# A change to a kernel

A Trainium2 kernel in Tile for eight cores. Each change is traced through the code before it is run; then its result is given, and at the end why.

## The inputs

From the reference program:

~~~python
D_MODEL = 1024
BATCH = 1
SEQ = 2048
DEPTH = 1
DEC_BATCH = 1
DEC_SEQ = 1024
PAST_LEN = 128
CONV_WIDTH = 512
CONV_KERNEL = 31
N_HEADS = 4
HEAD_DIM = 64
V_DIM = 2 * HEAD_DIM
ATTN_WIDTH = N_HEADS * V_DIM
QK_WIDTH = N_HEADS * 2 * HEAD_DIM
ROPE_THETA = 10000.0
Q_BLOCK = 128
ALPHA = (2.0 * DEPTH) ** 0.25
BETA = (8.0 * DEPTH) ** -0.25
LN_EPS = 1e-5
SPLIT_SIZES = (CONV_WIDTH, CONV_WIDTH, CONV_WIDTH,
               QK_WIDTH, QK_WIDTH, ATTN_WIDTH,
               ATTN_WIDTH,
               D_MODEL, D_MODEL)
IN_WIDTH = sum(SPLIT_SIZES)
SPLIT_POINTS = tuple(int(v) for v in np.cumsum(SPLIT_SIZES)[:-1])
kernel_name = "hybrid_conformer_diffattn_encoder"
_first_inputs = setup_float32
_narrow_inputs = setup_float32
~~~

The reference program's inputs, by name, type and shape, before any split over the cores:

~~~text
x_prompt: bfloat16 [1, 2048, 1024]
x_sample: bfloat16 [1, 1024, 1024]
w_in: bfloat16 [1, 1024, 5632]
b_in: bfloat16 [1, 5632]
conv_dw: bfloat16 [1, 31, 512]
conv_dw_b: bfloat16 [1, 512]
conv_ln_g: bfloat16 [1, 512]
conv_ln_b: bfloat16 [1, 512]
w_conv_proj: bfloat16 [1, 512, 1024]
b_conv_proj: bfloat16 [1, 1024]
lam_q1: bfloat16 [1, 64]
lam_k1: bfloat16 [1, 64]
lam_q2: bfloat16 [1, 64]
lam_k2: bfloat16 [1, 64]
subln_g: bfloat16 [1, 128]
w_attn_o: bfloat16 [1, 512, 1024]
w_out: bfloat16 [1, 1024, 1024]
b_out: bfloat16 [1, 1024]
ln_g: bfloat16 [1, 1024]
ln_b: bfloat16 [1, 1024]
~~~

## The kernel

This version passes the check below. Parts that the changes do not touch are left out, as marked.

~~~python
import ml_dtypes
import numpy as np
import concourse.bass as bass
from concourse import mybir
from concourse.libnrt import PhysicalAddress, get_dma_mask_from_physical
from concourse.libnrt_rust import logical_to_physical_core_id
BF = mybir.dt.bfloat16
F32 = mybir.dt.float32
I32 = mybir.dt.int32
AF = mybir.ActivationFunctionType
ALU = mybir.AluOpType
X = mybir.AxisListType.X
NC = 8
SEQ, DSEQ, D = 2048, 1024, 1024
SP, SS = SEQ // NC, DSEQ // NC
T = SP + SS
HALO = 15
TH = T + 4 * HALO
TAPS = 31
CW = SP + 2 * HALO + SS + 2 * HALO
CN = CW - 2 * HALO
ALPHA = 2.0 ** 0.25
LAM_INIT = 0.2
EPS = 1e-5
OSC = 2.0 ** -20
OCLAMP = 3.0e19 * OSC
SSQ_MAX = 3.4028234663852886e38 * OSC * OSC
GROUPS = [list(range(8))]
C_GA, C_GB, C_CG, C_Q, C_K, C_V, C_AG, C_MC, C_MA = 0, 512, 1024, 1536, 2048, 2560, 3072, 3584, 4608
B_DWB, B_LNG, B_LNB, B_CP, B_SUB = 44, 48, 52, 56, 64
KS = 4 * SS
V1 = 4 * 129
VP = 2 * V1 + 4
ARMS = 512
SAFE = 64.0 * 60.0 * 60.0
def input_shard_spec():
    return {}
def _tables():
    bf = ml_dtypes.bfloat16
    inv = 1.0 / np.power(10000.0, np.arange(0, 64, 2, dtype=np.float32) / 64.0)
    inv128 = np.tile(inv, 4)
# ... lines 42 to 66 left out
def kernel(tc, ins, outs):
# ... lines 68 to 71 left out
    pid = nc.sync.partition_id()
    w_in = ins["w_in"][0]
    import contextlib
    with contextlib.ExitStack() as st:
        st.enter_context(tc.manual_schedule())
        def sbp(name, bufs=1):
            return st.enter_context(tc.sbuf_pool(name=name, bufs=bufs))
        cp = sbp("cp")
        wp = sbp("wp", 4)
        ep = sbp("ep", 4)
        tp = sbp("tp", 2)
        sp_ = sbp("small", 4)
        pg = st.enter_context(tc.psum_pool(name="pg", bufs=2))
        pss = st.enter_context(tc.psum_pool(name="pss", bufs=2))
        pso = st.enter_context(tc.psum_pool(name="pso", bufs=2))
        mode = [0, "gosgos"]
        def gt(dt=F32, n=512):
            k = mode[1][mode[0] % len(mode[1])]
            mode[0] += 1
            if k == "o":
                return pso.tile([128, n], dt, name="o")
            if k == "s":
                w = pss.tile([128, 2 * n], dt, name="s")
                return w[:, 0:n]
            return pg.tile([128, n], dt, name="g")
        xp, xs = ins["x_prompt"][0], ins["x_sample"][0]
        cst = cp.tile([128, 4, 128], BF, name="cst")
        nc.scalar.dma_start(out=cst[:], in_=cst_d[:])
        ident, perm, bones, omean = cst[:, 0, :], cst[:, 1, :], cst[:, 2, :], cst[:, 3, :]
        def wload(c0, q=None, parts=1):
            t = wp.tile([128, 8, 512], BF, name="w")
            src = w_in[:, c0:c0 + 512].rearrange("(a p) f -> p a f", p=128)
            n = 512 // parts
            for i in range(parts):
                (q or nc.sync).dma_start(out=t[:, :, i * n:(i + 1) * n], in_=src[:, :, i * n:(i + 1) * n])
            return t
        w_gb = wp.tile([128, 8, 512], BF, name="w")
        gsrc = w_in[:, C_GB:C_GB + 512].rearrange("(a p) f -> p a f", p=128)
        xn = cp.tile([128, 3, D], BF, name="xn")
        xh = ep.tile([128, D], BF, name="e")
# ... lines 112 to 121 left out
        brow = cp.tile([128, 128], BF, name="brow")
        nc.vector.memset(brow[:], 0.0)
        def rowload(r0, ap, n):
            nc.gpsimd.dma_start(out=brow[r0:r0 + n, :], in_=ap.rearrange("(n p) -> n p", p=128))
# ... lines 126 to 131 left out
        cdw = cp.tile([TAPS, 512], BF, name="cdw")
        nc.gpsimd.dma_start(out=cdw[:], in_=ins["conv_dw"][0])
        w_ga = wload(C_GA)
        tab = cp.tile([128, 2 * T + 64], BF, name="tab")
# ... lines 136 to 139 left out
        bcst = cp.tile([128, 512 + 3 * D], BF, name="bcst")
        nc.sync.dma_start(out=bcst[:, 0:512], in_=ins["b_in"][0, C_V:C_V + 512].partition_broadcast(128))
        lamv = cp.tile([128, 4, 64], BF, name="lamv")
        for i, n in enumerate(("lam_q1", "lam_k1", "lam_q2", "lam_k2")):
            nc.sync.dma_start(out=lamv[:, i, :], in_=ins[n][0].partition_broadcast(128))
        xT = cp.tile([128, 8, TH], BF, name="xT")
# ... lines 146 to 154 left out
        bT = cp.tile([128, 128], F32, name="bT")
        ps = gt(BF, 1024)
        nc.tensor.transpose(ps[:, 0:128], brow[:], ident)
        nc.vector.tensor_copy(bT[:], ps[:, 0:128])
        bTh = cp.tile([128, 128], F32, name="bTh")
        nc.vector.tensor_scalar(bTh[:], in0=bT[:], scalar1=0.5, scalar2=None, op0=ALU.mult)
        cw = cp.tile([128, 4, 32], F32, name="cw")
        ps = gt(BF, 1024)
# ... lines 163 to 165 left out
        agsc = cp.tile([128, 1], F32, name="agsc")
        nc.vector.tensor_scalar(agsc[:], in0=bT[:, B_SUB:B_SUB + 1], scalar1=0.5 * (1.0 - LAM_INIT), scalar2=None, op0=ALU.mult)
        agb = cp.tile([128, 4], F32, name="agb")
        nc.vector.tensor_scalar(agb[:], in0=bT[:, C_AG // 128:C_AG // 128 + 4], scalar1=agsc[:], scalar2=None, op0=ALU.mult)
        cgb = cp.tile([128, 4], F32, name="cgb")
        nc.vector.tensor_scalar(cgb[:], in0=bT[:, C_CG // 128:C_CG // 128 + 4], scalar1=0.25, scalar2=None, op0=ALU.mult)
        mhalf = cp.tile([128, 1], F32, name="mhalf")
        nc.gpsimd.memset(mhalf[:], -0.5)
        def lam_setup():
            lp = sp_.tile([128, 2, 64], F32, name="lp", bufs=1)
            nc.vector.tensor_tensor(lp[:, 0, :], lamv[:, 0, :], lamv[:, 1, :], op=ALU.mult)
            nc.vector.tensor_tensor(lp[:, 1, :], lamv[:, 2, :], lamv[:, 3, :], op=ALU.mult)
            ls = sp_.tile([128, 2], F32, name="ls")
            nc.vector.tensor_reduce(ls[:], in_=lp[:], axis=X, op=ALU.add)
            le = sp_.tile([128, 2], F32, name="le")
            nc.scalar.activation(out=le[:], in_=ls[:], func=AF.Exp)
            nlam = cp.tile([128, 2], F32, name="nlam")
# ... lines 183 to 186 left out
        def proj(wt, j, n):
            ps = gt()
            for k in range(8):
                nc.tensor.matmul(ps[:, 0:n], lhsT=wt[:, k, j * 128:(j + 1) * 128], rhs=xT[:, k, 0:n], start=k == 0, stop=k == 7)
            return ps
        def bcol(c0, j):
            return c0 // 128 + j
        u = cp.tile([128, 4, CW], BF, name="u")
        uh = cp.tile([128, 4, 60], BF, name="uh")
        def glu(a):
            ps = proj(w_gb, a, TH)
            tb = tp.tile([128, 512], F32, name="tb")
# ... lines 199 to 201 left out
            av = tp.tile([128, 512], F32, name="av")
# ... lines 203 to 209 left out
        accs = [tp.tile([128, CN], F32, name=f"acc{a}", bufs=1) for a in range(4)]
        def taps(eng, a, n=TAPS):
            acc = accs[a]
            for j in range(n):
                if j == 0:
                    eng.tensor_scalar(acc[:], in0=u[:, a, 0:CN], scalar1=cw[:, a, 0:1], scalar2=bT[:, B_DWB + a:B_DWB + a + 1], op0=ALU.mult, op1=ALU.add)
                else:
                    eng.scalar_tensor_tensor(acc[:], in0=u[:, a, j:j + CN], scalar=cw[:, a, j:j + 1], in1=acc[:], op0=ALU.mult, op1=ALU.add)
                yield
        vq = []
        def run(q, n):
            while n and q:
                g = q.pop(0)
                try:
                    next(g)
                    q.append(g)
                    n -= 1
                except StopIteration:
                    pass
        def vec(n):
            run(vq, n)
        payk = cp.tile([128, 4 * SP], BF, name="payk")
        payv = cp.tile([128, VP], BF, name="payv")
        pays = cp.tile([128, KS + V1], BF, name="pays")
        qT = cp.tile([128, 4, T], BF, name="qT")
        qst = cp.tile([128, 4], F32, name="qst")
        kP = cp.tile([128, NC, 4 * SP], BF, name="kP")
        vP = cp.tile([128, NC, VP], BF, name="vP")
        kvS = cp.tile([128, NC, KS + V1], BF, name="kvS")
# ... lines 239 to 242 left out
        def rope(wt, c0, h, dst, stat, eng):
            ps = proj(wt, h, T)
            kb = tp.tile([128, CN], BF, name="kb")
            i = bcol(c0, h)
            nc.scalar.activation(out=kb[:, 0:T], in_=ps[:, 0:T], func=AF.Identity, bias=bT[:, i:i + 1])
            t1 = tp.tile([128, CN], BF, name="t1")
# ... lines 249 to 252 left out
            t2 = tp.tile([128, CN], BF, name="t2")
# ... lines 254 to 257 left out
            sq = tp.tile([128, CN], BF, name="sq")
# ... lines 259 to 265 left out
        def vproj(t):
            ps = gt()
            for k in range(8):
                nc.tensor.matmul(ps[:], lhsT=xT[:, k, t * 128:(t + 1) * 128], rhs=w_v[:, k, :], start=k == 0, stop=k == 7)
            dst = pv3[:, t, :, 0:128] if t < 2 else ps3[:, :, 0:128]
            nc.vector.tensor_tensor(dst, ps[:].rearrange("p (h e) -> p h e", h=4), bcst[:, 0:512].rearrange("p (h e) -> p h e", h=4), op=ALU.add)
        kst = cp.tile([128, 4], F32, name="kst")
        b_out, ln_g, ln_b = (bcst[:, 512 + i * D:512 + (i + 1) * D] for i in range(3))
        nc.gpsimd.dma_start(out=b_out, in_=ins["b_out"][0].partition_broadcast(128))
        for a in range(4):
            glu(a)
            if a == 0:
                nc.vector.tensor_scalar(b_out, in0=b_out, scalar1=1.0 / ALPHA, scalar2=None, op0=ALU.mult)
                for t in range(3):
                    nc.gpsimd.tensor_tensor(xn[:, t, :], xn[:, t, :], b_out, op=ALU.add)
            else:
                vq.append(taps(nc.vector, a, TAPS))
                vec(4 if a < 3 else 2)
        w_q = wload(C_Q)
        w_cg = wload(C_CG)
# ... lines 286 to 293 left out
        with tc.collective(replica_groups=GROUPS, shared_outs=[kP[:], vP[:], kvS[:]], sems=3) as cc:
            incs = []
            def bcast(n, o, i):
                incs.append(cc.remote_dma_broadcast_einops(o[:], i[:], remote_sem=cc.sems[n], repeat="R p f -> S p R f"))
# ... lines 298 to 316 left out
            for n, o in enumerate((kP, vP, kvS)):
                cc.wait_inc(cc.sems[n], incs[n], acquire=[o[:]])
        for i, n in ((1, "ln_g"), (2, "ln_b")):
            nc.gpsimd.dma_start(out=bcst[:, 512 + i * D:512 + (i + 1) * D], in_=ins[n][0].partition_broadcast(128))
        dgs = {}
        def conv_diag(a):
            cwb = sp_.tile([128, TAPS, 1], BF, name="cwb", bufs=2)
            nc.vector.tensor_copy(cwb[:, :, 0], cw[:, a, 0:TAPS])
            dg = wp.tile([128, 4096], BF, name="w")
            dgs[a] = dg[:, 0:TAPS * 128].rearrange("p (j q) -> p j q", j=TAPS)
            nc.gpsimd.tensor_tensor(dgs[a], ident.unsqueeze(1).to_broadcast([128, TAPS, 128]), cwb[:].to_broadcast([128, TAPS, 128]), op=ALU.mult)
        def conv_pe(a):
            ps = gt()
            for j in range(TAPS):
                nc.tensor.matmul(ps[:, 0:CN], lhsT=dgs[a][:, j, :], rhs=u[:, a, j:j + CN], start=j == 0, stop=j == TAPS - 1)
            nc.scalar.activation(out=accs[a][:], in_=ps[:, 0:CN], func=AF.Identity, bias=bT[:, B_DWB + a:B_DWB + a + 1])
# ... lines 333 to 340 left out
        cg = cp.tile([128, 4, T], BF, name="cg")
        ag = cp.tile([128, 4, T], BF, name="ag")
        def gate(wt, c0, j, dst, hscale, hbias):
            ps = proj(wt, j, T)
            t = tp.tile([128, 512], F32, name="tb")
            i = bcol(c0, j)
            nc.scalar.activation(out=t[:, 0:T], in_=ps[:, 0:T], func=AF.Tanh, scale=0.5, bias=bTh[:, i:i + 1])
            hh = tp.tile([128, 512], F32, name="av")
            nc.scalar.activation(out=hh[:, 0:T], in_=ps[:, 0:T], func=AF.Identity, scale=hscale, bias=hbias)
            nc.vector.scalar_tensor_tensor(dst, in0=t[:, 0:T], scalar=1.0, in1=hh[:, 0:T], op0=ALU.add, op1=ALU.mult)
        sig = cp.tile([128, 16, T], BF, name="sig")
        oc = cp.tile([128, 3, 4, 128], F32, name="oc")
        ss = cp.tile([128, 3, 4], F32, name="ss")
        slow = cp.tile([128, 3, 4, 128], BF, name="slow")
        nc.gpsimd.memset(slow[:], 0.0)
        flagf = cp.tile([128, 1], F32, name="flagf")
        flk = []
        flagt = cp.tile([1, 1], I32, name="flagt")
        oT = cp.tile([128, 4, T], BF, name="oT")
        ones = cp.tile([1, 128], BF, name="ones")
        nc.gpsimd.memset(ones[:], 1.0)
        kP4 = kP[:].rearrange("p r (h t) -> p r h t", h=4)
        kS4 = kvS[:, :, 0:KS].rearrange("p r (h t) -> p r h t", h=4)
        vP5 = vP[:, :, 0:2 * V1].rearrange("p r (t h e) -> p r t h e", t=2, h=4)
        vS5 = kvS[:, :, KS:KS + V1].rearrange("p r (t h e) -> p r t h e", t=1, h=4)
        kmb = sp_.tile([128, 1], BF, name="kmb")
        def flag1():
            km = sp_.tile([128, 4], F32, name="km")
            nc.vector.tensor_reduce(km[:], in_=vP[:, :, 2 * V1:VP].rearrange("p r h -> p h r"), axis=X, op=ALU.max)
            nc.vector.tensor_tensor(km[:], km[:], qst[:], op=ALU.mult)
            km1 = sp_.tile([128, 1], F32, name="km1")
            nc.vector.tensor_reduce(km1[:], in_=km[:], axis=X, op=ALU.max)
            nc.vector.tensor_scalar(kmb[:], in0=km1[:], scalar1=1.02, scalar2=None, op0=ALU.mult)
        def flag2():
            psf = gt(BF, 1024)
            nc.tensor.transpose(psf[0:1, 0:128], kmb[:], ident)
            kmx = sp_.tile([1, 1], BF, name="kmx")
            nc.vector.tensor_reduce(kmx[:], in_=psf[0:1, 0:128], axis=X, op=ALU.max)
            nc.vector.tensor_scalar(flagt[:], in0=kmx[:], scalar1=SAFE, scalar2=None, op0=ALU.is_lt)
            flk.append(kmx)
        def flag3():
            psb = gt()
            nc.tensor.matmul(psb[:, 0:1], lhsT=ones[:], rhs=flk[0][:], start=True, stop=True)
            nc.vector.tensor_scalar(flagf[:], in0=psb[:, 0:1], scalar1=SAFE, scalar2=None, op0=ALU.is_lt)
        def geom(prompt):
            nq = SP if prompt else SS
            k4, v5 = (kP4, vP5) if prompt else (kS4, vS5)
            return nq, 0 if prompt else SP, k4, v5, nq // 128, 512 // nq
        def evac(o, eng):
            oe = tp.tile([128, 258], F32, name="oe")
            (nc.scalar.copy if eng else nc.vector.tensor_copy)(oe[:], o[:, 0:258])
            return oe
        def normalize(oe, t, h):
            o2 = oe[:].rearrange("p (c e) -> p c e", c=2)
            r = sp_.tile([128, 2], F32, name="r")
            nc.vector.reciprocal(r[:].rearrange("p (c o) -> p c o", o=1), o2[:, :, 128:129])
            nc.vector.tensor_tensor(r[:], r[:], nlam[:], op=ALU.mult)
            tmp = sp_.tile([128, 128], F32, name="otmp", bufs=2)
            nc.vector.tensor_scalar(tmp[:], in0=o2[:, 1, 0:128], scalar1=r[:, 1:2], scalar2=None, op0=ALU.mult)
            nc.vector.scalar_tensor_tensor(oc[:, t, h, :], in0=o2[:, 0, 0:128], scalar=r[:, 0:1], in1=tmp[:], op0=ALU.mult, op1=ALU.add)
            nc.vector.tensor_scalar(oc[:, t, h, :], in0=oc[:, t, h, :], scalar1=OCLAMP, scalar2=-OCLAMP, op0=ALU.min, op1=ALU.max)
        def fin_sq(t0, t1, h):
            for t in range(t0, t1):
                sq = sp_.tile([128, 128], F32, name="osq", bufs=2)
                nc.scalar.activation(out=sq[:], in_=oc[:, t, h, :], func=AF.Square, accum_out=ss[:, t, h:h + 1])
        fins = {}
        def fin_stat(t0, t1, h):
            n = t1 - t0
            fin = sp_.tile([128, 2], F32, name="fin")
            rr = sp_.tile([128, 2], F32, name="rr")
            nc.vector.tensor_scalar(fin[:, 0:n], in0=ss[:, t0:t1, h], scalar1=SSQ_MAX, scalar2=None, op0=ALU.is_le)
            nc.vector.tensor_scalar(rr[:, 0:n], in0=ss[:, t0:t1, h], scalar1=1.0 / 128.0, scalar2=EPS * OSC * OSC, op0=ALU.mult, op1=ALU.add)
            nc.gpsimd.tensor_tensor(rr[:, 0:n], rr[:, 0:n], mhalf[:].to_broadcast([128, n]), op=ALU.pow)
            fins[0] = (fin, rr)
        def fin_on(t0, t1, h, fast=True):
            fin, rr = fins[0]
            n = t1 - t0
            if fast:
                nc.vector.scalar_tensor_tensor(rr[:, 0:n], in0=rr[:, 0:n], scalar=flagf[:], in1=fin[:, 0:n], op0=ALU.mult, op1=ALU.mult)
                on = tp.tile([128, 2, 128], BF, name="on")
            else:
                nc.vector.tensor_tensor(rr[:, 0:n], rr[:, 0:n], fin[:, 0:n], op=ALU.mult)
                on = slow[:, t0:t1, h, :]
            for t in range(t0, t1):
                nc.gpsimd.tensor_scalar(on[:, t - t0, :], in0=oc[:, t, h, :], scalar1=rr[:, t - t0:t - t0 + 1], scalar2=None, op0=ALU.mult)
            fins[1] = on
        def fin_tr(t0, t1, h):
            on = fins[1]
            ps = gt()
            for t in range(t0, t1):
                o = ps[:, (t - t0) * 128:(t - t0 + 1) * 128]
                nc.tensor.matmul(o, lhsT=on[:, t - t0, :], rhs=ident, start=True, stop=False)
                nc.tensor.matmul(o, lhsT=slow[:, t, h, :], rhs=ident, start=False, stop=True)
            c = slice(t0 * 128, t1 * 128)
            nc.vector.tensor_tensor(oT[:, h, c], ps[:, 0:(t1 - t0) * 128], ag[:, h, c], op=ALU.mult)
        def fallback():
            flag = nc.values_load(flagt[0:1, 0:1], min_val=0, max_val=1)
            with tc.If(flag == 0):
                for prompt in (False, True):
# ... lines 440 to 443 left out
                    for h in range(4):
                        for qt in range(nqt):
                            o = pso.tile([128, 512], F32, name="o")
                            for c in range(2):
                                ch = slice(c * 64, c * 64 + 64)
                                lq = qT[ch, h, q0 + qt * 128:q0 + (qt + 1) * 128]
                                mx = sp_.tile([128, 4], F32, name="mx")
                                def scores(g):
                                    s = pg.tile([128, 512], F32, name="g")
                                    nc.tensor.matmul(s[:].rearrange("p (r t) -> p r t", r=nr), lhsT=lq, rhs=k4[ch, g * nr:(g + 1) * nr, h, :], start=True, stop=True)
                                    return s
# ... lines 455 to 457 left out
                                nm = sp_.tile([128, 1], F32, name="nm")
                                nc.vector.tensor_reduce(nm[:], in_=mx[:, 0:ng], axis=X, op=ALU.max)
                                nc.vector.tensor_scalar(nm[:], in0=nm[:], scalar1=-0.125, scalar2=None, op0=ALU.mult)
                                for g in range(ng):
                                    s = scores(g)
                                    e = ep.tile([128, 2, 512], BF, name="e")
                                    nc.scalar.activation(out=e[:, 0, :], in_=s[:], func=AF.Exp, scale=0.125, bias=nm[:])
                                    pt = pg.tile([128, 1024], BF, name="g")
# ... lines 466 to 468 left out
                                    for b in range(4):
                                        r, tt = g * nr + b // nqt, b % nqt
                                        nc.tensor.matmul(o[:, c * 129:(c + 1) * 129], lhsT=e[:, 1, b * 128:(b + 1) * 128], rhs=v5[:, r, tt, h, :], start=c == 0 and g == 0 and b == 0, stop=c == 1 and g == ng - 1 and b == 3, skip_group_check=True)
                            normalize(evac(o, 0), t0 + qt, h)
                        fin_sq(t0, t0 + nqt, h)
                        fin_stat(t0, t0 + nqt, h)
                        fin_on(t0, t0 + nqt, h, fast=False)
        conv_diag(0)
        wms = [wload(C_MC)]
# ... lines 478 to 508 left out
        qz = cp.tile([128, 4, T], BF, name="qz")
        nc.vector.tensor_scalar(qz[:], in0=qT[:], scalar1=flagf[:], scalar2=None, op0=ALU.mult)
        fallback()
        mode[1] = "g"
        mps = [None]
        def mgate_half(i):
            g = i // 2
            if i % 2 == 0:
                mps[0] = gt()
            ps = mps[0]
            for k in range(4 * (i % 2), 4 * (i % 2) + 4):
                nc.tensor.matmul(ps[:, 0:T], lhsT=wms[g // 4][:, k, (g % 4) * 128:(g % 4 + 1) * 128], rhs=xT[:, k, 0:T], start=k == 0, stop=k == 7)
            if i % 2 == 1:
                t = tp.tile([128, 512], F32, name="tb")
                c = bcol(C_MC, g)
                nc.scalar.activation(out=t[:, 0:T], in_=ps[:, 0:T], func=AF.Tanh, scale=0.5, bias=bTh[:, c:c + 1])
                nc.gpsimd.tensor_scalar(sig[:, g, :], in0=t[:, 0:T], scalar1=0.5, scalar2=0.5, op0=ALU.mult, op1=ALU.add)
        uf = u[:, :, 0:T]
        ln = {}
        def ln_copy():
            ln["cb"] = []
            for a in range(4):
                cb = tp.tile([128, CN], BF, name="t2" if a % 2 else "sq")
                nc.gpsimd.tensor_copy(cb[:], accs[a][:])
                ln["cb"].append(cb)
        def ln_mean():
            psm = gt()
            for a in range(4):
                nc.tensor.matmul(psm[:, 0:CN], lhsT=omean, rhs=ln["cb"][a][:], start=a == 0, stop=a == 3)
            mean = tp.tile([128, CN], F32, name="mean", bufs=1)
            nc.vector.tensor_copy(mean[:], psm[:, 0:CN])
            ln["mean"] = mean
            ln["sq"] = []
        def ln_sub(a):
            nc.vector.tensor_tensor(accs[a][:], accs[a][:], ln["mean"][:], op=ALU.subtract)
        def ln_sq(a):
            if True:
                sq = tp.tile([128, CN], BF, name="kb" if a % 2 else "t1")
                if a % 2:
                    nc.scalar.activation(out=sq[:], in_=accs[a][:], func=AF.Square)
                else:
                    nc.gpsimd.tensor_tensor(sq[:], accs[a][:], accs[a][:], op=ALU.mult)
                ln["sq"].append(sq)
        def ln_var():
            psv = gt()
            for s, o in enumerate((0, 128, SP + 30)):
                for a in range(4):
                    nc.tensor.matmul(psv[:, s:s + 1], lhsT=ln["sq"][a][:, o:o + 128], rhs=omean[:, 0:1], start=a == 0, stop=a == 3)
            rv = sp_.tile([128, 3], F32, name="rv")
            nc.vector.tensor_scalar(rv[:], in0=psv[:, 0:3], scalar1=EPS, scalar2=None, op0=ALU.add)
            nc.gpsimd.tensor_tensor(rv[:], rv[:], mhalf[:].to_broadcast([128, 3]), op=ALU.pow)
            ln["rv"] = rv
        def ln_diag():
            rv = ln["rv"]
            nc.vector.tensor_scalar(rv[:], in0=rv[:], scalar1=512.0, scalar2=None, op0=ALU.mult)
            ln["dr"] = []
            for s in range(3):
                dr = tp.tile([128, 128], BF, name="dr", bufs=3)
                nc.vector.tensor_scalar(dr[:], in0=ident, scalar1=rv[:, s:s + 1], scalar2=None, op0=ALU.mult)
                ln["dr"].append(dr)
        def ln_rstd():
            psr = gt()
            for s in range(3):
                nc.tensor.matmul(psr[:, s * 128:(s + 1) * 128], lhsT=omean, rhs=ln["dr"][s][:], start=True, stop=True)
            rst = tp.tile([128, T], BF, name="rst", bufs=1)
            nc.vector.tensor_copy(rst[:], psr[:, 0:T])
            ln["rst"] = rst
        def ln_hat(a):
            rst = ln["rst"]
            gcol, bc = bT[:, B_LNG + a:B_LNG + a + 1], bT[:, B_LNB + a:B_LNB + a + 1]
            xhat = tp.tile([128, T], BF, name="xhat")
            nc.vector.tensor_tensor(xhat[:, 0:SP], accs[a][:, 0:SP], rst[:, 0:SP], op=ALU.mult)
            nc.vector.tensor_tensor(xhat[:, SP:T], accs[a][:, SP + 30:CN], rst[:, SP:T], op=ALU.mult)
            hl = tp.tile([128, T], BF, name="hl", bufs=4)
            nc.vector.tensor_scalar(hl[:], in0=xhat[:], scalar1=gcol, scalar2=bc, op0=ALU.mult, op1=ALU.add)
            ln["hl", a] = hl
        def ln_tanh(a):
            hl = ln["hl", a]
            t = tp.tile([128, 512], F32, name="av")
            nc.scalar.activation(out=t[:, 0:T], in_=hl[:], func=AF.Tanh, scale=0.5)
            nc.vector.scalar_tensor_tensor(hl[:], in0=t[:, 0:T], scalar=1.0, in1=hl[:], op0=ALU.add, op1=ALU.mult)
            nc.vector.tensor_tensor(uf[:, a, :], hl[:], cg[:, a, :], op=ALU.mult)
        mc = sig[:, 0:8, :]
        wl = {}
        def load_cp():
            wl["cp"] = wp.tile([128, 4, D], BF, name="w")
            nc.sync.dma_start(out=wl["cp"][:], in_=ins["w_conv_proj"][0].rearrange("(a p) f -> p a f", p=128))
        def load_ao():
            wl["ao"] = wp.tile([128, 4, D], BF, name="w")
            nc.sync.dma_start(out=wl["ao"][:], in_=ins["w_attn_o"][0].rearrange("(a p) f -> p a f", p=128))
        def load_o(hf):
            wl[hf] = wp.tile([128, 8, 512], BF, name="w")
            nc.sync.dma_start(out=wl[hf][:], in_=ins["w_out"][0][:, hf * 512:(hf + 1) * 512].rearrange("(a p) f -> p a f", p=128))
        def yconv(d):
            ps = gt()
            for k in range(4):
                nc.tensor.matmul(ps[:, 0:T], lhsT=wl["cp"][:, k, d * 128:(d + 1) * 128], rhs=uf[:, k, :], start=k == 0, stop=k == 3)
            nc.vector.scalar_tensor_tensor(mc[:, d, :], in0=ps[:, 0:T], scalar=bT[:, B_CP + d:B_CP + d + 1], in1=sig[:, d, :], op0=ALU.add, op1=ALU.mult)
        mg = cp.tile([128, 8, T], BF, name="mg")
        def yattn_mm(d, c0, n):
            c = slice(c0, c0 + n)
            ps = gt()
            for k in range(4):
                nc.tensor.matmul(ps[:, 0:n], lhsT=wl["ao"][:, k, d * 128:(d + 1) * 128], rhs=oT[:, k, c], start=k == 0, stop=k == 3)
            ya = tp.tile([128, SP], BF, name="ya")
            nc.vector.tensor_tensor(ya[:, 0:n], ps[:, 0:n], sig[:, 8 + d, c], op=ALU.mult)
            return ya
        def yattn_add(ya, d, c0, n):
            c = slice(c0, c0 + n)
            nc.vector.tensor_tensor(mg[:, d, c], ya[:, 0:n], mc[:, d, c], op=ALU.add)
        def yattn(ds, c0, n):
            prev = None
            for d in ds:
                cur = yattn_mm(d, c0, n)
                if prev is not None:
                    yattn_add(prev, d - 1, c0, n)
                prev = cur
            yattn_add(prev, ds[-1], c0, n)
        epst = cp.tile([128, 1], F32, name="epst")
        nc.gpsimd.memset(epst[:], EPS)
        def out_mm(t):
            z = [tp.tile([128, 512], F32, name=n) for n in ("tb", "av")]
            bs = sp_.tile([128, 2, 6], F32, name="bs")
            for hf in range(2):
                ps = gt()
                for k in range(8):
                    nc.tensor.matmul(ps[:], lhsT=mg[:, k, t * 128:(t + 1) * 128], rhs=wl[hf][:, k, :], start=k == 0, stop=k == 7)
                nc.vector.scalar_tensor_tensor(z[hf][:], in0=xn[:, t, hf * 512:(hf + 1) * 512], scalar=ALPHA, in1=ps[:], op0=ALU.mult, op1=ALU.add)
                nc.vector.bn_stats(out=bs[:, hf, :], in_=z[hf][:])
            mv = sp_.tile([128, 2], F32, name="mv")
            nc.vector.bn_aggr(out=mv[:], in_=bs[:])
            rs = sp_.tile([128, 2], F32, name="rs")
            nc.scalar.activation(out=rs[:, 0:1], in_=mv[:, 1:2], func=AF.Sqrt, bias=epst[:])
            nc.vector.reciprocal(rs[:, 0:1], rs[:, 0:1])
            nc.vector.tensor_scalar(rs[:, 1:2], in0=mv[:, 0:1], scalar1=rs[:, 0:1], scalar2=-1.0, op0=ALU.mult, op1=ALU.mult)
            ob = ep.tile([128, D], BF, name="e")
            for hf in range(2):
                s = slice(hf * 512, (hf + 1) * 512)
                nc.scalar.activation(out=ob[:, s], in_=z[hf][:], func=AF.Identity, scale=rs[:, 0:1], bias=rs[:, 1:2])
            return ob
        def out_ln(ob):
            for a, b in ((0, 512), (512, 1024)):
                nc.vector.tensor_tensor(ob[:, a:b], ob[:, a:b], ln_g[:, a:b], op=ALU.mult)
            for a, b in ((0, 512), (512, 1024)):
                nc.vector.tensor_tensor(ob[:, a:b], ob[:, a:b], ln_b[:, a:b], op=ALU.add)
        gas = [x[:, :, 0:D] for x in (kP, vP, kvS)]
        def send(cc, obs):
            for arm in tc.SwitchCoreId([mybir.EngineType.Pool], n=ARMS):
                rank = arm.logical % NC
                chip = [logical_to_physical_core_id(arm.logical - rank + r, arm.node_id_4) for r in range(NC)]
                to = PhysicalAddress.from_phys(chip[0], node_id=arm.node_id_4)
                masks = [get_dma_mask_from_physical(p, chip[0]) for p in chip]
                for t, ob in obs:
                    cc.remote_dma(gas[t][:, rank, :], ob[:], remote_sem=cc.sems[t], pid=to.pnc, routing_id=to.rid, dma_engine_mask=masks[rank])
                if rank == 0:
                    for t, ob in obs:
                        cc.wait_inc(cc.sems[t], sum(m.bit_count() for m in masks), acquire=[gas[t]])
            for t, ob in obs:
                if t < 2:
                    dst = outs[0][0].rearrange("(r i p) f -> i p r f", r=NC, i=2)[t]
                else:
                    dst = outs[1][0].rearrange("(r p) f -> p r f", r=NC)
                nc.sync.dma_start(out=dst, in_=gas[t])
        later = {}
        def at(n, f, *a):
            later.setdefault(n, []).append((f, a))
        seq = [(False, h, g, 2) for h in range(4) for g in range(2)] + [(True, h, g, 8) for h in range(4) for g in range(8)]
        halves = [n for n, (p, h, g, ng) in enumerate(seq) if not p or g < 6]
        at(9, load_cp)
        at(17, load_ao)
        at(25, load_o, 0)
        at(33, load_o, 1)
        L0 = 24
        def conv_end():
            vec(200)
        at(L0, conv_end)
        at(L0, ln_copy)
        at(L0 + 2, ln_mean)
        for a in range(4):
            at(L0 + 2 + a // 2, ln_sub, a)
            at(L0 + 4 + a // 2, ln_sq, a)
        at(L0 + 6, ln_var)
        at(L0 + 8, ln_diag)
        at(L0 + 10, ln_rstd)
        for a in range(4):
            at(L0 + 11 + a, ln_hat, a)
            at(L0 + 12 + a, ln_tanh, a)
        def qk(n):
            prompt, h, g, ng = seq[n]
            nq, q0, k4, v5, nqt, per = geom(prompt)
            s = pss.tile([128, 2, per, nq], F32, name="s")
            for i in range(per):
                r, tt = divmod(g * per + i, nqt)
                for c in range(2):
                    nc.tensor.matmul(s[:, c, i, :], lhsT=k4[c * 64:c * 64 + 64, r, h, tt * 128:(tt + 1) * 128], rhs=qz[c * 64:c * 64 + 64, h, q0:q0 + nq], start=True, stop=True)
            e = ep.tile([128, 2, per, nq], BF, name="e")
            nc.scalar.activation(out=e[:], in_=s[:], func=AF.Exp, scale=0.125)
            return e
        os = {}
        def pv(n, e, now):
            prompt, h, g, ng = seq[n]
            nq, q0, k4, v5, nqt, per = geom(prompt)
            if g == 0:
                os[0] = [pso.tile([128, 512], F32, name="o") for _ in range(nqt)]
            for i in range(per):
                r, tt = divmod(g * per + i, nqt)
                for qt in range(nqt):
                    for c in range(2):
                        nc.tensor.matmul(os[0][qt][:, c * 129:(c + 1) * 129], lhsT=e[:, c, i, qt * 128:(qt + 1) * 128], rhs=v5[:, r, tt, h, :], start=g == 0 and i == 0 and c == 0, stop=g == ng - 1 and i == per - 1 and c == 1, skip_group_check=True)
            if g == ng - 1:
                t0 = 0 if prompt else 2
                oes = [evac(os[0][qt], qt) for qt in range(nqt)]
                for qt in range(nqt):
                    normalize(oes[qt], t0 + qt, h)
                for i, f in enumerate((fin_sq, fin_stat, fin_on, fin_tr)):
                    at(now + 1 + i + i // 3, f, t0, t0 + nqt, h)
        def events(n):
            for f, a in later.pop(n, []):
                f(*a)
        for n in range(0, len(seq), 2):
            e0 = qk(n)
            e1 = qk(n + 1)
            for i in (n, n + 1):
                if i in halves:
                    mgate_half(halves.index(i))
            events(n)
            pv(n, e0, n + 1)
            vec(2)
            events(n + 1)
            pv(n + 1, e1, n + 1)
            vec(2 if seq[n + 1][2] < seq[n + 1][3] - 2 else 3)
        n = len(seq) - 1
        mode[1] = "gs"
        for d in range(8):
            yconv(d)
            events(n + 1 + d)
        assert not later, later
        mode[1] = "gosgos"
        yattn(range(8), SP, SS)
        ob = out_mm(2)
        with tc.collective(replica_groups=GROUPS, shared_outs=gas, sems=3) as cc:
            yattn(range(0, 4), 0, SP)
            out_ln(ob)
            send(cc, [(2, ob)])
            yattn(range(4, 8), 0, SP)
            obs = []
            for t in range(2):
                ob = out_mm(t)
                out_ln(ob)
                obs.append((t, ob))
            send(cc, obs)
~~~

## The check

Each version is built for the chip and then run in the instruction-level simulator with its race detector on. The run must end, and the outputs must be finite and agree with the reference within bounds. A version can fail by a data race, a semaphore race, a deadlock, NaN or inf, wrong values, a read of memory that it has not written, or a refusal by the build. The simulator fills memory that was never written with NaN and refuses most reads of bytes that still belong to an earlier tile. Tile gives a tile its slot at its first write; tiles of one tag take their slots in the order in which the code first writes them, while other ready work may be reordered; a deadlock over slots is found when the kernel is built.

## Change 1, to the kernel above

~~~diff
--- before.py
+++ after.py
@@ -216,6 +216,20 @@
                 else:
                     eng.scalar_tensor_tensor(acc[:], in0=u[:, a, j:j + CN], scalar=cw[:, a, j:j + 1], in1=acc[:], op0=ALU.mult, op1=ALU.add)
                 yield
+        NPT = 14
+        accp = tp.tile([128, CN], F32, name="accp", bufs=1)
+        def pool_taps():
+            for j in range(TAPS - NPT, TAPS):
+                if j == TAPS - NPT:
+                    nc.gpsimd.tensor_scalar(accp[:], in0=u[:, 1, j:j + CN], scalar1=cw[:, 1, j:j + 1], scalar2=None, op0=ALU.mult)
+                else:
+                    pr = tp.tile([128, CN], F32, name="pr", bufs=1)
+                    nc.gpsimd.tensor_scalar(pr[:], in0=u[:, 1, j:j + CN], scalar1=cw[:, 1, j:j + 1], scalar2=None, op0=ALU.mult)
+                    nc.gpsimd.tensor_tensor(accp[:], accp[:], pr[:], op=ALU.add)
+                yield
+        pq = [pool_taps()]
+        def poolv(n):
+            run(pq, n)
         vq = []
         def run(q, n):
             while n and q:
@@ -279,7 +293,7 @@
                 for t in range(3):
                     nc.gpsimd.tensor_tensor(xn[:, t, :], xn[:, t, :], b_out, op=ALU.add)
             else:
-                vq.append(taps(nc.vector, a, TAPS))
+                vq.append(taps(nc.vector, a, TAPS - NPT if a == 1 else TAPS))
                 vec(4 if a < 3 else 2)
         w_q = wload(C_Q)
         w_cg = wload(C_CG)
@@ -386,12 +400,8 @@
             nq = SP if prompt else SS
             k4, v5 = (kP4, vP5) if prompt else (kS4, vS5)
             return nq, 0 if prompt else SP, k4, v5, nq // 128, 512 // nq
-        def evac(o, eng):
-            oe = tp.tile([128, 258], F32, name="oe")
-            (nc.scalar.copy if eng else nc.vector.tensor_copy)(oe[:], o[:, 0:258])
-            return oe
         def normalize(oe, t, h):
-            o2 = oe[:].rearrange("p (c e) -> p c e", c=2)
+            o2 = oe[:, 0:258].rearrange("p (c e) -> p c e", c=2)
             r = sp_.tile([128, 2], F32, name="r")
             nc.vector.reciprocal(r[:].rearrange("p (c o) -> p c o", o=1), o2[:, :, 128:129])
             nc.vector.tensor_tensor(r[:], r[:], nlam[:], op=ALU.mult)
@@ -469,11 +479,12 @@
                                     for b in range(4):
                                         r, tt = g * nr + b // nqt, b % nqt
                                         nc.tensor.matmul(o[:, c * 129:(c + 1) * 129], lhsT=e[:, 1, b * 128:(b + 1) * 128], rhs=v5[:, r, tt, h, :], start=c == 0 and g == 0 and b == 0, stop=c == 1 and g == ng - 1 and b == 3, skip_group_check=True)
-                            normalize(evac(o, 0), t0 + qt, h)
+                            normalize(o, t0 + qt, h)
                         fin_sq(t0, t0 + nqt, h)
                         fin_stat(t0, t0 + nqt, h)
                         fin_on(t0, t0 + nqt, h, fast=False)
         conv_diag(0)
+        poolv(1)
         wms = [wload(C_MC)]
         for j in range(4):
             gate(w_cg, C_CG, j, cg[:, j, :], 0.25, cgb[:, j:j + 1])
@@ -605,155 +616,194 @@
                 nc.tensor.matmul(ps[:, 0:T], lhsT=wl["cp"][:, k, d * 128:(d + 1) * 128], rhs=uf[:, k, :], start=k == 0, stop=k == 3)
             nc.vector.scalar_tensor_tensor(mc[:, d, :], in0=ps[:, 0:T], scalar=bT[:, B_CP + d:B_CP + d + 1], in1=sig[:, d, :], op0=ALU.add, op1=ALU.mult)
         mg = cp.tile([128, 8, T], BF, name="mg")
-        def yattn_mm(d, c0, n):
-            c = slice(c0, c0 + n)
-            ps = gt()
-            for k in range(4):
-                nc.tensor.matmul(ps[:, 0:n], lhsT=wl["ao"][:, k, d * 128:(d + 1) * 128], rhs=oT[:, k, c], start=k == 0, stop=k == 3)
-            ya = tp.tile([128, SP], BF, name="ya")
-            nc.vector.tensor_tensor(ya[:, 0:n], ps[:, 0:n], sig[:, 8 + d, c], op=ALU.mult)
-            return ya
-        def yattn_add(ya, d, c0, n):
-            c = slice(c0, c0 + n)
-            nc.vector.tensor_tensor(mg[:, d, c], ya[:, 0:n], mc[:, d, c], op=ALU.add)
-        def yattn(ds, c0, n):
-            prev = None
-            for d in ds:
-                cur = yattn_mm(d, c0, n)
-                if prev is not None:
-                    yattn_add(prev, d - 1, c0, n)
-                prev = cur
-            yattn_add(prev, ds[-1], c0, n)
+        yps = {}
+        def yattn_mm(t, b, k0=0, k1=4):
+            if k0 == 0:
+                yps[t, b] = gt()
+            ps = yps[t, b]
+            for i in range(4):
+                d = 4 * b + i
+                for k in range(k0, k1):
+                    nc.tensor.matmul(ps[:, i * 128:(i + 1) * 128], lhsT=wl["ao"][:, k, d * 128:(d + 1) * 128], rhs=oT[:, k, t * 128:(t + 1) * 128], start=k == 0 and i == 0, stop=k == 3 and i == 3, skip_group_check=True)
+        def yattn_out(t, b):
+            c, r = slice(t * 128, (t + 1) * 128), slice(4 * b, 4 * b + 4)
+            ya = tp.tile([128, 4, 128], BF, name="ya")
+            nc.vector.tensor_tensor(ya[:], yps[t, b][:].rearrange("p (d q) -> p d q", d=4), sig[:, 8 + 4 * b:12 + 4 * b, c], op=ALU.mult)
+            nc.vector.tensor_tensor(mg[:, r, c], ya[:], mc[:, r, c], op=ALU.add)
+        def yattn(t, b):
+            yattn_mm(t, b)
+            yattn_out(t, b)
         epst = cp.tile([128, 1], F32, name="epst")
         nc.gpsimd.memset(epst[:], EPS)
-        def out_mm(t):
-            z = [tp.tile([128, 512], F32, name=n) for n in ("tb", "av")]
-            bs = sp_.tile([128, 2, 6], F32, name="bs")
-            for hf in range(2):
-                ps = gt()
-                for k in range(8):
-                    nc.tensor.matmul(ps[:], lhsT=mg[:, k, t * 128:(t + 1) * 128], rhs=wl[hf][:, k, :], start=k == 0, stop=k == 7)
-                nc.vector.scalar_tensor_tensor(z[hf][:], in0=xn[:, t, hf * 512:(hf + 1) * 512], scalar=ALPHA, in1=ps[:], op0=ALU.mult, op1=ALU.add)
-                nc.vector.bn_stats(out=bs[:, hf, :], in_=z[hf][:])
+        zt = {}
+        def out_mm(t, q):
+            hf = q // 2
+            if q == 0:
+                zt[t] = [[tp.tile([128, 512], F32, name=n) for n in ("tb", "av")], sp_.tile([128, 2, 6], F32, name="bs"), None]
+            if q % 2 == 0:
+                zt[t][2] = gt()
+            for k in range(4 * (q % 2), 4 * (q % 2) + 4):
+                nc.tensor.matmul(zt[t][2][:], lhsT=mg[:, k, t * 128:(t + 1) * 128], rhs=wl[hf][:, k, :], start=k == 0, stop=k == 7)
+        def out_z(t, hf):
+            z, bs, ps = zt[t]
+            nc.vector.scalar_tensor_tensor(z[hf][:], in0=xn[:, t, hf * 512:(hf + 1) * 512], scalar=ALPHA, in1=ps[:], op0=ALU.mult, op1=ALU.add)
+            nc.vector.bn_stats(out=bs[:, hf, :], in_=z[hf][:])
+        def out_stat(t):
             mv = sp_.tile([128, 2], F32, name="mv")
-            nc.vector.bn_aggr(out=mv[:], in_=bs[:])
+            nc.vector.bn_aggr(out=mv[:], in_=zt[t][1][:])
             rs = sp_.tile([128, 2], F32, name="rs")
-            nc.scalar.activation(out=rs[:, 0:1], in_=mv[:, 1:2], func=AF.Sqrt, bias=epst[:])
-            nc.vector.reciprocal(rs[:, 0:1], rs[:, 0:1])
-            nc.vector.tensor_scalar(rs[:, 1:2], in0=mv[:, 0:1], scalar1=rs[:, 0:1], scalar2=-1.0, op0=ALU.mult, op1=ALU.mult)
-            ob = ep.tile([128, D], BF, name="e")
-            for hf in range(2):
-                s = slice(hf * 512, (hf + 1) * 512)
-                nc.scalar.activation(out=ob[:, s], in_=z[hf][:], func=AF.Identity, scale=rs[:, 0:1], bias=rs[:, 1:2])
-            return ob
-        def out_ln(ob):
-            for a, b in ((0, 512), (512, 1024)):
-                nc.vector.tensor_tensor(ob[:, a:b], ob[:, a:b], ln_g[:, a:b], op=ALU.mult)
-            for a, b in ((0, 512), (512, 1024)):
-                nc.vector.tensor_tensor(ob[:, a:b], ob[:, a:b], ln_b[:, a:b], op=ALU.add)
-        gas = [x[:, :, 0:D] for x in (kP, vP, kvS)]
-        def send(cc, obs):
+            nc.vector.tensor_scalar(rs[:, 1:2], in0=mv[:, 1:2], scalar1=EPS, scalar2=None, op0=ALU.add)
+            nc.gpsimd.tensor_tensor(rs[:, 0:1], rs[:, 1:2], mhalf[:], op=ALU.pow)
+            zt[t] += [mv, rs]
+        halfs = (slice(0, 512), slice(512, 1024))
+        def out_ln(t):
+            z, bs, ps, mv, rs = zt[t]
+            ob = xn[:, t, :]
+            nb = sp_.tile([128, 1], F32, name="nb")
+            nc.vector.tensor_scalar(nb[:], in0=mv[:, 0:1], scalar1=rs[:, 0:1], scalar2=-1.0, op0=ALU.mult, op1=ALU.mult)
+            for hf, s in enumerate(halfs):
+                nc.scalar.activation(out=ob[:, s], in_=z[hf][:], func=AF.Identity, scale=rs[:, 0:1], bias=nb[:])
+            for s in halfs:
+                nc.gpsimd.tensor_tensor(ob[:, s], ob[:, s], ln_g[:, s], op=ALU.mult)
+                nc.gpsimd.tensor_tensor(ob[:, s], ob[:, s], ln_b[:, s], op=ALU.add)
+        def out_ln_dve(t):
+            z, bs, ps, mv, rs = zt[t]
+            ob = xn[:, t, :]
+            for hf, s in enumerate(halfs):
+                nc.vector.scalar_tensor_tensor(z[hf][:], in0=z[hf][:], scalar=mv[:, 0:1], in1=ln_g[:, s], op0=ALU.subtract, op1=ALU.mult)
+            for hf, s in enumerate(halfs):
+                nc.vector.scalar_tensor_tensor(ob[:, s], in0=z[hf][:], scalar=rs[:, 0:1], in1=ln_b[:, s], op0=ALU.mult, op1=ALU.add)
+        g2 = nc.dram_tensor("gather_s", [NC, 128, D], BF)
+        g0 = nc.dram_tensor("gather_p0", [NC, 128, D], BF)
+        gS, gP0 = g2[:, :, :], g0[:, :, :]
+        gP1 = kvS[:, :, 0:D]
+        out_p = outs[0][0].rearrange("(r i p) f -> i r p f", r=NC, i=2)
+        out_s = outs[1][0].rearrange("(r p) f -> r p f", r=NC)
+        pieces = {
+            2: [(0, xn[:, 2, :], lambda r: gS[r], gS, out_s)],
+            0: [(1, xn[:, 0, :], lambda r: gP0[r], gP0, out_p[0])],
+            1: [(2 + i, xn[i * 64:i * 64 + 64, 1, :], (lambda r, i=i: gP1[i * 64:i * 64 + 64, r, :]), gP1[i * 64:i * 64 + 64],
+                 out_p[1][:, i * 64:i * 64 + 64, :].rearrange("r p f -> p r f")) for i in range(2)],
+        }
+        def send(t):
+            cc = ccs[0]
             for arm in tc.SwitchCoreId([mybir.EngineType.Pool], n=ARMS):
                 rank = arm.logical % NC
                 chip = [logical_to_physical_core_id(arm.logical - rank + r, arm.node_id_4) for r in range(NC)]
                 to = PhysicalAddress.from_phys(chip[0], node_id=arm.node_id_4)
                 masks = [get_dma_mask_from_physical(p, chip[0]) for p in chip]
-                for t, ob in obs:
-                    cc.remote_dma(gas[t][:, rank, :], ob[:], remote_sem=cc.sems[t], pid=to.pnc, routing_id=to.rid, dma_engine_mask=masks[rank])
+                for n, ob, dst, buf, o in pieces[t]:
+                    cc.remote_dma(dst(rank), ob, remote_sem=cc.sems[n], pid=to.pnc, routing_id=to.rid, dma_engine_mask=masks[rank])
                 if rank == 0:
-                    for t, ob in obs:
-                        cc.wait_inc(cc.sems[t], sum(m.bit_count() for m in masks), acquire=[gas[t]])
-            for t, ob in obs:
-                if t < 2:
-                    dst = outs[0][0].rearrange("(r i p) f -> i p r f", r=NC, i=2)[t]
-                else:
-                    dst = outs[1][0].rearrange("(r p) f -> p r f", r=NC)
-                nc.sync.dma_start(out=dst, in_=gas[t])
+                    for n, ob, dst, buf, o in pieces[t]:
+                        cc.wait_inc(cc.sems[n], sum(m.bit_count() for m in masks), acquire=[buf])
+            for n, ob, dst, buf, o in pieces[t]:
+                nc.sync.dma_start(out=o, in_=buf)
         later = {}
         def at(n, f, *a):
             later.setdefault(n, []).append((f, a))
-        seq = [(False, h, g, 2) for h in range(4) for g in range(2)] + [(True, h, g, 8) for h in range(4) for g in range(8)]
-        halves = [n for n, (p, h, g, ng) in enumerate(seq) if not p or g < 6]
-        at(9, load_cp)
-        at(17, load_ao)
-        at(25, load_o, 0)
-        at(33, load_o, 1)
-        L0 = 24
+        seq = [(2, h, g) for h in range(4) for g in range(2)] + [(t, h, g) for t in range(2) for h in range(4) for g in range(4)]
+        NG = {0: 4, 1: 4, 2: 2}
+        M1 = 26
+        for i in range(32):
+            at(i * M1 // 32, mgate_half, i)
+        at(M1 * 10 // 32, load_cp)
+        at(M1 * 18 // 32, load_ao)
+        at(M1 * 26 // 32, load_o, 0)
+        at(M1, load_o, 1)
+        fill = [(yconv, d) for d in range(8)]
+        for t in (2, 0):
+            fill += [(yattn, t, 0), (yattn, t, 1)]
+            fill += [(out_mm, t, 0), (out_mm, t, 1), (out_mm, t, 2), (out_mm, t, 3)]
+        L0 = 15
         def conv_end():
             vec(200)
+            poolv(200)
+            nc.vector.tensor_tensor(accs[1][:], accs[1][:], accp[:], op=ALU.add)
         at(L0, conv_end)
         at(L0, ln_copy)
-        at(L0 + 2, ln_mean)
+        at(L0 + 1, ln_mean)
         for a in range(4):
-            at(L0 + 2 + a // 2, ln_sub, a)
-            at(L0 + 4 + a // 2, ln_sq, a)
-        at(L0 + 6, ln_var)
-        at(L0 + 8, ln_diag)
-        at(L0 + 10, ln_rstd)
+            at(L0 + 1 + a // 2, ln_sub, a)
+            at(L0 + 2 + a // 2, ln_sq, a)
+        at(L0 + 4, ln_var)
+        at(L0 + 5, ln_diag)
+        at(L0 + 6, ln_rstd)
         for a in range(4):
-            at(L0 + 11 + a, ln_hat, a)
-            at(L0 + 12 + a, ln_tanh, a)
+            at(L0 + 7 + a, ln_hat, a)
+            at(L0 + 8 + a, ln_tanh, a)
+        F0 = L0 + 12
+        for i, (f, *a) in enumerate(fill):
+            n = F0 + i * (40 - F0) // len(fill)
+            at(n, f, *a)
+            if f is out_mm:
+                t, q = a
+                if q % 2:
+                    at(n, out_z, t, q // 2)
+                if q == 3:
+                    at(n, out_stat, t)
+                    at(n + 1, out_ln, t)
+                    at(n + 1, send, t)
         def qk(n):
-            prompt, h, g, ng = seq[n]
-            nq, q0, k4, v5, nqt, per = geom(prompt)
-            s = pss.tile([128, 2, per, nq], F32, name="s")
-            for i in range(per):
-                r, tt = divmod(g * per + i, nqt)
+            t, h, g = seq[n]
+            s = pss.tile([128, 2, 4, 128], F32, name="s")
+            for i in range(4):
+                r, tt = (g * 4 + i, 0) if t == 2 else divmod(g * 4 + i, 2)
                 for c in range(2):
-                    nc.tensor.matmul(s[:, c, i, :], lhsT=k4[c * 64:c * 64 + 64, r, h, tt * 128:(tt + 1) * 128], rhs=qz[c * 64:c * 64 + 64, h, q0:q0 + nq], start=True, stop=True)
-            e = ep.tile([128, 2, per, nq], BF, name="e")
+                    k4 = kS4 if t == 2 else kP4
+                    nc.tensor.matmul(s[:, c, i, :], lhsT=k4[c * 64:c * 64 + 64, r, h, tt * 128:(tt + 1) * 128], rhs=qz[c * 64:c * 64 + 64, h, t * 128:(t + 1) * 128], start=True, stop=True)
+            e = ep.tile([128, 2, 4, 128], BF, name="e")
             nc.scalar.activation(out=e[:], in_=s[:], func=AF.Exp, scale=0.125)
             return e
         os = {}
-        def pv(n, e, now):
-            prompt, h, g, ng = seq[n]
-            nq, q0, k4, v5, nqt, per = geom(prompt)
+        def pv(n, e):
+            t, h, g = seq[n]
             if g == 0:
-                os[0] = [pso.tile([128, 512], F32, name="o") for _ in range(nqt)]
-            for i in range(per):
-                r, tt = divmod(g * per + i, nqt)
-                for qt in range(nqt):
-                    for c in range(2):
-                        nc.tensor.matmul(os[0][qt][:, c * 129:(c + 1) * 129], lhsT=e[:, c, i, qt * 128:(qt + 1) * 128], rhs=v5[:, r, tt, h, :], start=g == 0 and i == 0 and c == 0, stop=g == ng - 1 and i == per - 1 and c == 1, skip_group_check=True)
-            if g == ng - 1:
-                t0 = 0 if prompt else 2
-                oes = [evac(os[0][qt], qt) for qt in range(nqt)]
-                for qt in range(nqt):
-                    normalize(oes[qt], t0 + qt, h)
-                for i, f in enumerate((fin_sq, fin_stat, fin_on, fin_tr)):
-                    at(now + 1 + i + i // 3, f, t0, t0 + nqt, h)
+                os[0] = pso.tile([128, 512], F32, name="o")
+            for i in range(4):
+                r, tt = (g * 4 + i, 0) if t == 2 else divmod(g * 4 + i, 2)
+                v5 = vS5 if t == 2 else vP5
+                for c in range(2):
+                    nc.tensor.matmul(os[0][:, c * 129:(c + 1) * 129], lhsT=e[:, c, i, :], rhs=v5[:, r, tt, h, :], start=g == 0 and i == 0 and c == 0, stop=g == NG[t] - 1 and i == 3 and c == 1, skip_group_check=True)
+            if g == NG[t] - 1:
+                normalize(os[0], t, h)
+                for f, m in ((fin_sq, 1), (fin_stat, 2), (fin_on, 3), (fin_tr, 5)):
+                    at(n + m, f, t, t + 1, h)
         def events(n):
             for f, a in later.pop(n, []):
                 f(*a)
+        ccs = []
         for n in range(0, len(seq), 2):
+            if n == 12:
+                ccs.append(st.enter_context(tc.collective(replica_groups=GROUPS, shared_outs=[gS, gP0, gP1], sems=4)))
             e0 = qk(n)
             e1 = qk(n + 1)
-            for i in (n, n + 1):
-                if i in halves:
-                    mgate_half(halves.index(i))
             events(n)
-            pv(n, e0, n + 1)
-            vec(2)
+            pv(n, e0)
+            vec(3)
+            poolv(1)
             events(n + 1)
-            pv(n + 1, e1, n + 1)
-            vec(2 if seq[n + 1][2] < seq[n + 1][3] - 2 else 3)
-        n = len(seq) - 1
-        mode[1] = "gs"
-        for d in range(8):
-            yconv(d)
-            events(n + 1 + d)
+            pv(n + 1, e1)
+            vec(3)
+            poolv(1)
+        n = len(seq)
+        mode[1] = "sg"
+        events(n)
+        events(n + 1)
+        yattn_mm(1, 0, 0, 3)
+        events(n + 2)
+        yattn_mm(1, 1, 0, 3)
+        events(n + 3)
+        events(n + 4)
         assert not later, later
-        mode[1] = "gosgos"
-        yattn(range(8), SP, SS)
-        ob = out_mm(2)
-        with tc.collective(replica_groups=GROUPS, shared_outs=gas, sems=3) as cc:
-            yattn(range(0, 4), 0, SP)
-            out_ln(ob)
-            send(cc, [(2, ob)])
-            yattn(range(4, 8), 0, SP)
-            obs = []
-            for t in range(2):
-                ob = out_mm(t)
-                out_ln(ob)
-                obs.append((t, ob))
-            send(cc, obs)
+        for b in range(2):
+            yattn_mm(1, b, 3, 4)
+        for b in range(2):
+            yattn_out(1, b)
+        for q in range(4):
+            out_mm(1, q)
+            if q % 2:
+                out_z(1, q // 2)
+        out_stat(1)
+        out_ln_dve(1)
+        send(1)
~~~

### Trace

1. Hunks in order.
- `pool_taps`: new tags `accp`, `pr` in `tp` (one buffer each). Taps 17..30 of channel 1 move to GpSimd, and `taps` for a=1 stops at 17.
- `evac` and tag `oe` go; `normalize` reads the `o` PSUM tile.
- `poolv(1)` follows `conv_diag(0)`.
- `yattn_*`: one bank carries four d-blocks; `ya` becomes [128,4,128].
- `out_mm` splits into quarters, and the result lands in `xn`.
- `send`: DRAM `gather_s` and `gather_p0`, kvS for t=1, four semaphores, collective opened at n=12.
- Event schedule, `seq`, `qk` and `pv` are rewritten per 128-query tile.

2. Taps. `taps` covers j=0..16 with the bias. The pool covers j=17 (initial write), 18, ..., 30, which is 14 trips. `u[:, 1, j:j + CN]` at j=30 ends at 444 = CW. `conv_end` drains both queues, then adds `accp` into `accs[1]`, all at event 15, before `ln_copy`. `run` is defined after `poolv` but before its first call. GpSimd operands are SBUF. Total 17+14=31.

3. Does `normalize` break the one-PSUM-input limit? The Trainium skill's PSUM page says a second PSUM tensor input reads as zeros. `reciprocal` has one; `tmp` has one plus a pointer scalar; the last has in0 PSUM and in1 `tmp` in SBUF. Legal. The slot of `o` (two buffers) is held until those DVE reads finish, and Tile orders the next writer after them.

4. Attention indices. For t=2, g=0,1 and i=0..3 give r=0..7, tt=0. For t<2, g*4+i runs 0..15; divmod by 2 gives r=0..7, tt=0,1. Queries t*128..t*128+127 end at 384. Start falls once per bank at g=0, i=0, c=0; columns 129..257 then find clear bits and overwrite. PSUM totals 2+4+2 = 8 banks.

5. Late events. Groups end at 1,3,5,7, then 11,15,19,23, then 27,31,35,39. `fin_on` is at +3 and `fin_tr` at +5. At event 6, `fin_tr` h=0 was appended by `pv(1)` and `fin_on` h=1 by `pv(3)`, so `fins[1]` is read before it is replaced. `fins[0]` is set at 3, used at 4, reset at 5. Consistent.

6. Slots of `g` (two): which tiles stay open? `mgate_half` i falls at i*26//32, so pairs can straddle events. Pair 8/9 is at 6/7 with one `fin_tr` between. Pair 18/19 is at 14/15 with none. Pair 20/21 is at 16/17: event 16 runs `mgate_half(20)`, `ln_mean`, the two `ln_sub`, then `fin_tr` from `pv(11)`. Two further `g` tiles come while one is open. Would that block? `psm` is read only by the `mean` copy, already issued, so its slot becomes free, and slots come from a free pool at first write. `fin_tr` can take that slot; a strictly rotating allocator would instead close a cycle on PE. Pair 24/25 at 19/20 has only `ln_var` between; pair 30/31 at 24/25 has only `fin_tr`. `out_mm` openings at 33 and 37 close at 34 and 38 with no other `g` tile. Free-pool allocation closes this.

7. Tail, mode "sg". Allocations before the last `out_mm` calls are `fin_tr`(40), y(1,0), y(1,1), `fin_tr`(44), alternating tags. Each tag has one open y tile and at most one other. `yattn_mm(1,b,0,3)` needs heads 0..2; head 2's `fin_tr` is at 35+5=40, run first. Head 3's is at 44, before the k=3 matmuls.

8. `yattn_mm` flags: start only at i=0, k=0. The Trainium skill's PSUM page allows `first_mm` on only the first matmul in a bank when the groups use disjoint columns. Blocks are 128 columns each, and the later k=3 matmuls find their bits set. Nothing else starts in that bank meanwhile.

9. Producers before readers. `load_cp` at 8 follows wms[0]'s last use at 5; `load_ao` at 14 follows 12; `load_o(0)` at 21 follows 18; `load_o(1)` at 26 follows 25. `ln_tanh` is at 23..26 and `yconv` at 27..31. `yattn(2)` is at 32, its oT done at 12; `yattn(0)` at 36, its oT done at 28. `out_mm(2)` is at 33..35, `out_ln` and `send` at 36. Ordered.

10. Output norm. The variance goes through add EPS, then `pow` with `mhalf`, equal to the reciprocal root. `out_ln` uses scale rs and bias -mean*rs. `out_ln_dve` computes (z-mean)*g*rs+b. `xn[:, t, :]` is read by `out_z` before being overwritten. Values agree.

11. Space. Printed `cp` is about 129.7 kB, `wp` 32,768, `ep` 8,192. `tp` moves from about 33.4 kB: -2,064 (`oe`), +1,024 (`ya`), +3,328 (`accp`, `pr`), near 35.7 kB. Small tiles with 32-byte padding take about 5 kB. The sum is about 211,400 of about 212,800 bytes. It fits on printed tiles; left-out lines could add some, so the total cannot be finished.

12. Collective. `gP1` is kvS columns 0..1023 of 1028; its reads end with n=7 and `fallback`, and opening comes at n=12. The ExitStack closes it before the pools. Each of the eight ranks sends once per semaphore, and rank 0 waits for `sum(m.bit_count() for m in masks)` on each of four distinct semaphores. For t=1 the halves use semaphores 2 and 3 and disjoint partitions.

13. Who writes `gS` on ranks 1..7? Every remote write goes to `chip[0]`, yet `nc.sync.dma_start(out=o, in_=buf)` is outside the arm and runs on every rank. On ranks 1..7 the DRAM tensor is then copied unwritten into that rank's output. Earlier those ranks copied leftover K and V, also not the answer, so their outputs cannot be what is compared. A DMA only moves those bytes and no arithmetic reads them. Whether the simulator rejects a DRAM-to-DRAM copy of never-written bytes is not settled by printed code. This stays the largest open risk.

14. Ordering on rank 0: `acquire=[buf]` on the wait ties the sync DMA behind Pool's wait. The Trainium skill's DMA page requires the full increment before dependent reads, and the full count is awaited. Pool blocking there starves no sender, since each core sends before it waits.

15. Weighing. No certain fault emerges. The riskiest new access is the gather read on ranks 1..7 (a G or E outcome if checked). Next are the three `g` tiles at event 16, closed by free-slot allocation, and the tight SBUF total. On rank 0, `cc.wait_inc(cc.sems[n], ..., acquire=[buf])` closes the gather read. The forecast is a pass, with moderate confidence.

Verdict before the run: it passes the check (chance of passing: 57 in 100).

### Result

The version produced NaN or inf.

~~~text
concourse.bass_interp.WorkerFailure: Worker process crashed during simulation: 8 (exit code 1)
Worker 8 raised bass_rust.NonfiniteError: gather_s has 1048576 nan elements, 100%
~~~

## Trying a fix

Step 13 found it. The message's 1,048,576 elements are 8 × 128 × 1024, all of `gather_s`: a core outside rank 0 receives nothing there. `gather_p0` has the same slip. A local fill before the collective opens gives both copies written bytes and keeps the gather design.

~~~diff
--- before.py
+++ after.py
@@ -677,4 +677,6 @@
         g0 = nc.dram_tensor("gather_p0", [NC, 128, D], BF)
         gS, gP0 = g2[:, :, :], g0[:, :, :]
+        for gd in (gS, gP0):
+            nc.sync.dma_start(out=gd.rearrange("r p f -> p r f"), in_=kP[:])
         gP1 = kvS[:, :, 0:D]
         out_p = outs[0][0].rearrange("(r i p) f -> i r p f", r=NC, i=2)
~~~

`kP` is [128, 8, 1024] in bfloat16 and fully received before attention, so one finite copy fills each DRAM buffer without more SBUF. Both fills precede the collective at n=12, whose opening must order them before the peers' writes, as it orders the last `kvS` reads. Rank 0 still waits for its full counts. The new risk is that ordering for DRAM; a race hidden by the first failure also remains possible. Chance of passing: 70 in 100.

The patched version passed the check.

The run confirms that no build, race or value fault is reported once both buffers are filled; the patched version was not run on a chip. It only quiets the check: ranks 1 to 7 still copy out something other than the answer, now K data from the two filled buffers. It adds two 2 MiB copies on the sync queue and takes back no part of the change. That `kP` is "fully received" rests partly on the left-out `bcast` calls. `gP1` needs no fill, as `kvS` is received earlier.

## Why change 1 failed

The deciding rule is in the check's text and the message: memory never written is filled with NaN, and a copy that reads such bytes from DRAM fails. It applies to each rank that copies a buffer out, whether or not its result is used.

In the first kernel the same unconditional copy read `gas`, which is `kP`, `vP` and `kvS`. The earlier broadcast had filled these on all ranks, and that protected it.

On a chip only the checker objects: ranks 1 to 7 would copy leftover DRAM bytes into outputs that rank 0's result does not use (not run).

The trace in hindsight. Step 13 found the copy and then let it go: "Whether the simulator rejects a DRAM-to-DRAM copy of never-written bytes is not settled by printed code." The check's text makes unwritten memory NaN and asks for finite outputs. That no arithmetic reads the bytes is no defence. That those outputs "cannot be what is compared" follows from the first kernel's pass, but it excuses only wrong values there, not NaN. Step 15 should have ranked this certain.

Step 14 is false in "Pool's wait" and "Pool blocking there". By default `cc.wait_inc` executes nothing and holds no engine; later accesses to the `acquire` buffers wait. After the join these wait for the largest count over the arms, on ranks 1 to 7 too, through padding.

Step 6 names five straddling pairs, but `at(i * M1 // 32, mgate_half, i)` gives more: 2/3 at 1/2, 4/5 at 3/4, 6/7 at 4/5, 12/13, 14/15, 22/23 and 28/29. It also omits the `out_mm` tiles open from 34 to 35 and from 38 to 39. The patched version kept all of these and passed, so none was a fault.

To carry over. When a gather buffer moves from SBUF that every core has already filled to a fresh DRAM tensor written only on the root, check every core that still copies it out. Under this checker an unconditional copy of never-written bytes fails even where the result is unused.
